# A change to a kernel

A Trainium2 kernel in Tile for eight cores. Each change is traced through the code before it is run; then its result is given, and at the end why.

## The inputs

From the reference program:

~~~python
D_MODEL = 1024
BATCH = 1
SEQ = 1024
DEPTH = 2
N_META = 16
BLOCK = 128
WINDOW = 128
A_HEADS = 8
A_KV_HEADS = 2
A_HEAD_DIM = 64
A_WIDTH = A_HEADS * A_HEAD_DIM
B_HEADS = 8
B_NOPE_DIM = 64
B_ROPE_DIM = 32
B_V_DIM = 64
B_WIDTH = B_HEADS * B_V_DIM
Q_LORA_RANK = 256
KV_LORA_RANK = 128
MIX_WIDTH = A_WIDTH + B_WIDTH
IN_SIZES = (A_WIDTH, A_KV_HEADS * A_HEAD_DIM, A_KV_HEADS * A_HEAD_DIM, A_WIDTH,
            Q_LORA_RANK, KV_LORA_RANK, B_ROPE_DIM, B_WIDTH)
IN_WIDTH = 2 * A_WIDTH + 2 * A_KV_HEADS * A_HEAD_DIM + Q_LORA_RANK + KV_LORA_RANK + B_ROPE_DIM + B_WIDTH
N_BUCKETS = 32
MAX_DISTANCE = 128
ROPE_THETA = 10000.0
EPS = 1e-6
kernel_name = "hymba_swa_mla_hybrid_encoder"
_drawn_inputs = setup_float32
def setup_float32(seed: int = 0) -> dict:
    key = jax.random.key(0)
    ks = jax.random.split(key, 16)
    f32 = jnp.float32
    nrm = lambda k, s, sc: jax.random.normal(k, s, f32) * sc
    gain = lambda k, s: 1.0 + 0.1 * jax.random.normal(k, s, f32)
    return {
        "x": nrm(ks[0], (BATCH, SEQ, D_MODEL), 1.0),
        "meta_tokens": nrm(ks[1], (N_META, D_MODEL), 1.0),
        "rel_bias_table": nrm(ks[2], (N_BUCKETS, A_HEADS), 0.5),
        "norm_in": gain(ks[3], (DEPTH, D_MODEL)),
        "w_in": nrm(ks[4], (DEPTH, D_MODEL, IN_WIDTH), D_MODEL ** -0.5),
        "sink_a": nrm(ks[5], (DEPTH, A_HEADS), 0.5),
        "norm_q_lat": gain(ks[6], (DEPTH, Q_LORA_RANK)),
        "w_uq": nrm(ks[7], (DEPTH, Q_LORA_RANK, B_HEADS * (B_NOPE_DIM + B_ROPE_DIM)), Q_LORA_RANK ** -0.5),
        "norm_kv_lat": gain(ks[8], (DEPTH, KV_LORA_RANK)),
        "w_ukv": nrm(ks[9], (DEPTH, KV_LORA_RANK, B_HEADS * (B_NOPE_DIM + B_V_DIM)), KV_LORA_RANK ** -0.5),
        "norm_out_a": gain(ks[10], (DEPTH, A_WIDTH)),
        "norm_out_b": gain(ks[11], (DEPTH, B_WIDTH)),
        "w_out": nrm(ks[12], (DEPTH, MIX_WIDTH, D_MODEL), MIX_WIDTH ** -0.5),
        "norm_final": gain(ks[13], (D_MODEL,)),
    }
def setup_float32(seed=0):
    import zlib
    import numpy as np
    out = dict(_drawn_inputs(seed))
    spreads = {}
    factors = {'sink_a': 8.0}
    for name, (base, spread) in spreads.items():
        noise = np.random.default_rng([zlib.crc32(name.encode()), seed]).standard_normal(out[name].shape)
        drawn = base * np.exp(spread * noise) if base else spread * noise
        out[name] = __import__('jax').numpy.asarray(drawn.astype(out[name].dtype))
    for name, factor in factors.items():
        out[name] = (out[name] * factor).astype(out[name].dtype)
    return out
def setup_inputs():
    return {k: jnp.asarray(v).astype(jnp.bfloat16) for k, v in setup_float32(0).items()}
~~~

## The kernel

This version passes the check below. Parts that the changes do not touch are left out, as marked.

~~~python
import numpy as np
import ml_dtypes
import concourse.bass as bass
from concourse import mybir
BF = mybir.dt.bfloat16
F32 = mybir.dt.float32
I32 = mybir.dt.int32
ET = mybir.EngineType
AF = mybir.ActivationFunctionType
OP = mybir.AluOpType
AX = mybir.AxisListType
ALL = [list(range(8))]
EPS = 1e-6
CORES = ("core_a", "core_b", "hbm")
NEG = -30000.0
SEG2 = 400
SEG3 = SEG2 + 511
NVEC = SEG3 + 256
BUCKET_STARTS = [0, 1, 2, 3, 4, 5, 6, 7, 8, 12, 16, 23, 32, 46, 64, 91]
def input_shard_spec():
    return {
        "x": (None, CORES, None),
        "meta_tokens": (CORES, None),
        "w_uq": (None, None, CORES),
        "w_ukv": (None, None, CORES),
    }
def _bucket(rel):
    n = abs(rel)
    b = max(i for i, s in enumerate(BUCKET_STARTS) if n >= s)
    return b + (16 if rel > 0 else 0)
def _onehot():
    m = np.zeros((33, NVEC), np.float32)
    for x in range(SEG2):
        m[_bucket(x - SEG2), x] = 1.0
    for x in range(511):
        rel = x - 255
        if abs(rel) <= 128:
            m[_bucket(rel), SEG2 + x] = 1.0
        else:
            m[32, SEG2 + x] = 1.0
    m[32, SEG3:] = 1.0
    return m.astype(ml_dtypes.bfloat16)
def _perms():
    m = np.zeros((128, 264), np.float32)
    m[:, 0:128] = np.eye(128)
    m[:, 128:256] = np.fliplr(np.eye(128))
    for p in range(8):
        m[p, 256 + (p ^ 1)] = 1.0
    return m.astype(ml_dtypes.bfloat16)
def _rope(scale):
    half = 16
    freqs = (10000.0 ** (-np.arange(half, dtype=np.float32) / half)).astype(np.float32)
    pos = np.zeros((8, 130), np.float32)
    for r in range(8):
        pos[r, :128] = 16 + 128 * r + np.arange(128)
        pos[r, 128:] = 2 * r + np.arange(2)
    ang = pos.reshape(1, -1) * freqs[:, None]
    c, s = np.cos(ang), np.sin(ang)
    return (np.concatenate([c, c, -s, s], 0) * scale).astype(np.float32)
class Op:
    def __init__(self, ways, deps, new, use, at, tail):
        self.ways, self.deps, self.new, self.use, self.at, self.tail = ways, list(deps), new, use, at, tail
        self.end = None
class Order:
    BUFS = {"pa": 4, "ps": 3, "pv": 1}
    def __init__(self, alloc):
        self.alloc, self.ops, self.tiles, self.users = alloc, [], {}, {}
        self.queue = {t: [] for t in self.BUFS}
    def op(self, eng, dur, fn, deps=(), new=None, use=(), at=0, tail=0, alt=None):
        o = Op([(eng, dur, fn)] + ([alt] if alt else []), deps, new, use, at, tail)
        self.ops.append(o)
        for k in tuple(use) + ((new[0],) if new else ()):
            self.users.setdefault(k, []).append(o)
        return o
    def emit(self, o, way, end=0.0):
        if o.new:
            self.tiles[o.new[0]] = self.alloc(o.new[1])
            self.queue[o.new[1]].append(o.new[0])
        way[2]()
        o.eng, o.end = way[0], end
    def now(self, *ops):
        for o in ops:
            self.emit(o, o.ways[0])
    @staticmethod
    def lat(a, b):
        return 200 if a == "PE" and b != "PE" else 0 if a == b == "PE" else 130
    def run(self):
        todo = [o for o in self.ops if o.end is None]
        prio = {}
        after = {}
        for o in self.ops:
            for d in o.deps:
                after.setdefault(d, []).append(o)
        def rank(o):
            if o not in prio:
                prio[o] = o.ways[0][1] + max([o.tail] + [rank(n) + self.lat(o.ways[0][0], n.ways[0][0]) for n in after.get(o, ())])
            return prio[o]
        for o in todo:
            rank(o)
        free = {"PE": 0, "ACT": 0, "DVE": 0, "POOL": 0}
        while todo:
            best = []
            for o in todo:
                if any(d.end is None for d in o.deps):
                    continue
                prev = []
                if o.new:
                    q = self.queue[o.new[1]]
                    nb = self.BUFS[o.new[1]]
                    if len(q) >= nb:
                        prev = self.users[q[-nb]]
                        if any(u.end is None for u in prev):
                            continue
                for w in o.ways:
                    t = max([free[w[0]], o.at] + [d.end + self.lat(d.eng, w[0]) for d in list(o.deps) + prev])
                    best.append((t, t + w[1], o, w))
            first = min(b[0] for b in best)
            t, end, o, w = max((b for b in best if b[0] <= first + 60), key=lambda b: (prio[b[2]], -b[1]))
            alt = min((b for b in best if b[2] is o), key=lambda b: b[1])
            t, end, o, w = alt
            self.emit(o, w, end)
            free[w[0]] = end
            todo.remove(o)
        return max(free.values())
def kernel(tc, ins, outs):
    nc = tc.nc
    out = outs[0]
    from contextlib import ExitStack
    with ExitStack() as ctx:
        cst = ctx.enter_context(tc.sbuf_pool(name="cst", bufs=1))
        wk = ctx.enter_context(tc.sbuf_pool(name="wk", bufs=2))
        w1 = ctx.enter_context(tc.sbuf_pool(name="w1", bufs=1))
        wop = ctx.enter_context(tc.sbuf_pool(name="wop", bufs=2))
        wcp = ctx.enter_context(tc.sbuf_pool(name="wcp", bufs=4))
        sm = ctx.enter_context(tc.sbuf_pool(name="sm", bufs=4))
        psp = ctx.enter_context(tc.psum_pool(name="psp", bufs=2))
        drp = ctx.enter_context(tc.tile_pool(name="drp", bufs=1, space=bass.MemoryType.DRAM))
        ctx.enter_context(tc.manual_schedule())
        def PS(tag):
            return psp.tile([128, 512], F32, name=tag, tag=tag, bufs={"pa": 4, "ps": 3, "pv": 1}[tag])
        nc.scalar.preload_act_table_set("natural_log_exp_and_others")
        def open_layer():
            b = {}
            b["GK"] = w1.tile([128, 8, 130], BF, name="GK", tag="GK")
            b["GQ"] = w1.tile([128, 8, 260], BF, name="GQ", tag="GQ")
            b["KA"] = KA0
            b["YR"] = w1.tile([128, 8, 64], BF, name="YR", tag="YR")
            b["YBm"] = w1.tile([64, 8, 2], BF, name="YBm", tag="YBm")
            cm = tc.collective(replica_groups=ALL, shared_outs=[b["GK"][:], b["GQ"][:], b["KA"][64:128], KV[:, 1:9], b["YR"][:], b["YBm"][:]], sems=5)
            b["cm"] = cm
            b["cc"] = cm.__enter__()
            return b
        KV = cst.tile([128, 10, 260], BF, name="KV")
        KA0 = cst.tile([128, 8, 130], BF, name="KA0")
        bufs0 = open_layer()
        pid_g = nc.gpsimd.partition_id()
        ident_d = nc.inline_tensor(_perms(), name="ident_c")
        oneh_d = nc.inline_tensor(_onehot(), name="onehot_c")
        ropeq_d = nc.inline_tensor(_rope(96.0 ** -0.5), name="ropeq_c")
        ropek_d = nc.inline_tensor(_rope(1.0), name="ropek_c")
        cid = cst.tile([128, 264], BF, name="cid")
        nc.sync.dma_start(out=cid[:], in_=ident_d[:, :])
        ident, flip, swap2 = cid[:, 0:128], cid[:, 128:256], cid[:, 256:264]
        gr = cst.tile([16, 128], BF, name="gr")
        nc.sync.dma_start(out=gr[:], in_=ins["norm_in"].rearrange("l (k p) -> (l k) p", p=128))
        x_sb = cst.tile([128, 1024], BF, name="x_sb")
        nc.sync.dma_start(out=x_sb[:], in_=ins["x"][0])
        m_sb = cst.tile([2, 1024], BF, name="m_sb")
        nc.sync.dma_start(out=m_sb[:], in_=ins["meta_tokens"][:, :])
        wA, wB, wC, wD, wE, wO = {}, {}, {}, {}, {}, {}
        dmas = {}
        eng = nc.sync
        def load_a(l):
            w = ins["w_in"][l].rearrange("(k p) c -> p k c", p=128)
            wA[l] = cst.tile([128, 8, 448], BF, name=f"wA{l}")
            dmas["A", l] = [eng.dma_start(out=wA[l][:, 0:4, 0:416], in_=w[:, 0:4, 1280:1696]),
                            eng.dma_start(out=wA[l][:, 4:8, 0:416], in_=w[:, 4:8, 1280:1696])]
        def swap_a(l):
            e = nc.vector if l == 0 else nc.gpsimd
            e.tensor_copy(wA[l][:, :, 416:432], wA[l][:, :, 400:416])
            e.tensor_copy(wA[l][:, :, 432:448], wA[l][:, :, 384:400])
        def load_x(l, store, key, c0, c1, nm):
            w = ins["w_in"][l].rearrange("(k p) c -> p k c", p=128)
            store[l] = (cst.tile([128, 8, c1 - c0], BF, name=f"{nm}{l}") if key == "B" else
                        wcp.tile([128, 8, 512], BF, name=f"{nm}{l}", tag="wcde"))
            dmas[key, l] = [eng.dma_start(out=store[l][:, 0:4], in_=w[:, 0:4, c0:c1]),
                            eng.dma_start(out=store[l][:, 4:8], in_=w[:, 4:8, c0:c1])]
        def load_o(l):
            w = ins["w_out"][l].rearrange("(e p) d -> p e d", p=128)
            wO[l] = wop.tile([128, 8, 1024], BF, name=f"wO{l}", tag="wO")
            dmas["O", l] = [eng.dma_start(out=wO[l][:, 2 * i:2 * i + 2], in_=w[:, 2 * i:2 * i + 2]) for i in range(4)]
        def after(insts, other):
            for i in insts:
                tc.add_manual_dep(i.ins, other.ins.name,
                                  mybir.DependencyInfo(mybir.DependencyClass.Sync, mybir.DependencyReason.DATA),
                                  reason="keep the DMA queues clear for an exchange")
        load_a(0)
        pid_s = nc.sync.partition_id()
        ropek = cst.tile([128, 130], F32, name="ropek")
        nc.sync.dma_start(out=ropek[64:128, :], in_=ropek_d[:, bass.ds(pid_s * 130, 130)])
        load_x(0, wB, "B", 512, 768, "wB")
        wuq, wukv = {}, {}
        wuq_raw = cst.tile([128, 2, 2, 96], BF, name="wuq_raw")
        wukv_raw = cst.tile([128, 2, 128], BF, name="wukv_raw")
        nc.sync.dma_start(out=wukv_raw[:], in_=ins["w_ukv"].rearrange("l p c -> p l c"))
        nc.sync.dma_start(out=wuq_raw[:], in_=ins["w_uq"].rearrange("l (k p) c -> p l k c", p=128))
        ropeq = cst.tile([128, 8, 130], F32, name="ropeq")
        nc.sync.dma_start(out=ropeq[64:128], in_=ropeq_d[:, :].rearrange("p (r t) -> p r t", r=8))
        oneh = w1.tile([33, NVEC], BF, name="oneh", tag="ez")
        nc.sync.dma_start(out=oneh[:], in_=oneh_d[:, :])
        load_x(0, wC, "C", 0, 512, "wC")
        gr2 = cst.tile([22, 128], BF, name="gr2")
        for nm, r0, r1 in (("norm_q_lat", 0, 4), ("norm_kv_lat", 4, 6), ("norm_out_a", 6, 14), ("norm_out_b", 14, 22)):
            nc.gpsimd.dma_start(out=gr2[r0:r1, :], in_=ins[nm].rearrange("l (k p) -> (l k) p", p=128))
        tab = cst.tile([33, 8], BF, name="tab")
        nc.vector.memset(tab[32:33, :], NEG)
        nc.gpsimd.dma_start(out=tab[0:32, :], in_=ins["rel_bias_table"][:, :])
        snk_b = cst.tile([128, 2, 8], BF, name="snk_b")
        snkm_b = cst.tile([8, 2, 2], BF, name="snkm_b")
# ... lines 220 to 224 left out
        ones = cst.tile([128, 128], BF, name="ones")
        twos = cst.tile([128, 128], BF, name="twos")
        nc.vector.memset(ones[:], 1.0)
        warm = cst.tile([128, 512], BF, name="warm")
        nc.vector.memset(warm[:], 0.5)
        def warm_up(n, tag="pv"):
            ps = PS(tag)
            for _ in range(n):
                nc.tensor.matmul(ps[:, :], lhsT=ones[:], rhs=warm[:], start=True, stop=True)
        warm_up(7)
        nc.vector.memset(twos[:], 2.0)
        gin_t = cst.tile([128, 16], F32, name="gin_t")
# ... lines 237 to 240 left out
        h0 = cst.tile([128, 8, 130], F32, name="h0")
        u0 = wk.tile([128, 8, 130], BF, name="u", tag="u")
        sq0 = w1.tile([128, 8, 130], BF, name="sq", tag="sq")
# ... lines 244 to 261 left out
        KMt = cst.tile([128, 128], BF, name="KMt")
        nc.gpsimd.memset(KMt[:], 0.0)
        VA = cst.tile([128, 9, 128], BF, name="VA")
        kband = cst.tile([128, 402], BF, name="kband")
        nc.gpsimd.memset(kband[:, 400:402], 0.0)
        QM = cst.tile([128, 2, 8], BF, name="QM")
        QA = cst.tile([128, 8, 130], BF, name="QA")
        nc.gpsimd.memset(QA[64:128, 0:4], 0.0)
        nc.gpsimd.memset(QA[0:64, 4:8], 0.0)
        km = cst.tile([128, 146], BF, name="km")
        nc.gpsimd.memset(km[:, 144:146], 0.0)
        swap_a(0)
        lim = cst.tile([1, 1], F32, name="lim")
# ... lines 275 to 278 left out
        gall = cst.tile([128, 22], F32, name="gall")
        gam = cst.tile([128, 2, 8], BF, name="gam")
        def small_weights():
            g2 = PS("pa")
            nc.tensor.matmul(g2[:, 0:22], lhsT=gr2[:], rhs=ident[0:22, 0:22], start=True, stop=True)
            nc.scalar.copy(gall[:], g2[:, 0:22])
            for l in range(2):
                wuq[l] = cst.tile([128, 2, 128], BF, name=f"wuq{l}")
                wukv[l] = cst.tile([128, 128], BF, name=f"wukv{l}")
            scale_weights(0)
        def scale_weights(l):
            gq_ = gall[:, 0:4].rearrange("p (l k) -> p l k", l=2)
            nc.gpsimd.tensor_scalar_mul(wukv[l][:], wukv_raw[:, l], gall[:, 4 + l:5 + l])
            for k in range(2):
                nc.gpsimd.tensor_scalar_mul(wuq[l][:, k, 0:96], wuq_raw[:, l, k, :], gq_[:, l, k:k + 1])
            nc.gpsimd.tensor_copy(wuq[l][:, :, 96:112], wuq[l][:, :, 80:96])
            nc.gpsimd.tensor_copy(wuq[l][:, :, 112:128], wuq[l][:, :, 64:80])
            if l == 0:
                return
            for part in range(2):
                nc.gpsimd.tensor_copy(gam[:, :, part * 4:part * 4 + 4],
                                      gall[:, 6 + part * 8:14 + part * 8].rearrange("p (l k) -> p l k", l=2))
        bias = cst.tile([128, 8, 402], BF, name="bias")
        biasm = cst.tile([8, 2, 146], BF, name="biasm")
        def bias_vec():
            vec_d = drp.tile([8, NVEC], BF, name="vec_d")
            vec = w1.tile([8, NVEC], BF, name="vec", tag="P")
            for i, c0 in enumerate(range(0, NVEC, 512)):
                c1 = min(NVEC, c0 + 512)
                ps = PS("pa")
                nc.tensor.matmul(ps[0:8, 0:c1 - c0], lhsT=tab[:], rhs=oneh[:, c0:c1], start=True, stop=True)
                (nc.scalar.copy if i == 0 else nc.vector.tensor_copy)(vec[:, c0:c1], ps[0:8, 0:c1 - c0])
            return vec_d, vec
        def bias_tables(vec_d, vec):
            d = [nc.sync.dma_start(out=vec_d[:], in_=vec[:])]
            vt = vec_d[:, :].tensor
            def toep(off, np_, width):
                return bass.AP(vt, off, [[1, np_], [NVEC, 8], [1, width]])
            off_prev = (pid_s == 0) * (SEG3 - SEG2) + SEG2
            off_next = (pid_s == 7) * (SEG3 - SEG2 - 256) + (SEG2 + 256)
            off_meta = (SEG2 - 143) - ((pid_s >= 1) + (pid_s >= 2)) * 128
            nc.sync.dma_start(out=bias[:, :, 16:144], in_=toep(off_prev, 128, 128))
            nc.sync.dma_start(out=bias[:, :, 144:272], in_=toep(SEG2 + 128, 128, 128))
            nc.sync.dma_start(out=bias[:, :, 272:400], in_=toep(off_next, 128, 128))
            nc.sync.dma_start(out=bias[:, :, 0:16], in_=toep(off_meta, 128, 16))
            for hh in range(4):
                off = (SEG2 + 254 + hh * NVEC) - pid_s * 2
                nc.sync.dma_start(out=biasm[hh * 2:hh * 2 + 2, :, 0:144], in_=bass.AP(vt, off, [[1, 2], [4 * NVEC, 2], [1, 144]]))
            return d
        def rsq(out_ap, in_ap, scale, tmp, eps=EPS):
            nc.scalar.activation(tmp, in_ap, AF.Ln, bias=eps, scale=scale)
            nc.scalar.activation(out_ap, tmp, AF.Exp, scale=-0.5)
        def layer(l, u, sq, last, b):
            T = 128 if last else 130
            cc, GK, GQ, KA, YR, YBm = b["cc"], b["GK"], b["GQ"], b["KA"], b["YR"], b["YBm"]
            s1, s2, s3, s4, s5 = cc.sems
            psC = PS("pa")
            for j in range(3):
# ... lines 337 to 339 left out
            csq = wk.tile([128, 3, 130], BF, name="csq", tag="csq")
# ... lines 341 to 344 left out
            r = wk.tile([128, 130], F32, name="r", tag="r")
            tmp = wk.tile([128, 130], F32, name="tmp", tag="tmp")
            rsq(r[:], psM[:, 0:130], 1.0 / 1024, tmp[:])
            ee = wk.tile([128, 130], F32, name="ee", tag="ee")
# ... lines 349 to 356 left out
            csr = wk.tile([128, 130], F32, name="csr", tag="csr")
            v = w1.tile([128, 2, 130], F32, name="v", tag="v")
            f = w1.tile([128, 2, 130], F32, name="f", tag="f")
            krt = wk.tile([128, 130], F32, name="krt", tag="krt")
            kr = wk.tile([128, 130], BF, name="kr", tag="kr")
            r8 = wk.tile([128, 130], F32, name="r8", tag="r8")
# ... lines 363 to 368 left out
            mine = w1.tile([128, 3, 130], BF, name="mine", tag="mine")
            nc.vector.tensor_tensor(mine[:, 2], psC[:, 260:390], f[:, 1], op=OP.mult)
            nc.vector.tensor_tensor(kr[96:128], krt[64:96], krt[96:128], op=OP.add)
            inc1 = cc.remote_dma_broadcast_einops(GK[:], mine[:, 2], remote_sem=s1, repeat="R p f -> S p R f")
            inc1 += cc.remote_dma_broadcast_einops(KA[64:128], kr[64:128, :], remote_sem=s1, repeat="R p f -> S p R f")
            sent = nc.vector.tensor_tensor(mine[:, 0:2], psC[:, 0:260].rearrange("p (a t) -> p a t", t=130),
                                           f[:, 0:1, :].broadcast_to([128, 2, 130]), op=OP.mult)
            inc5 = cc.remote_dma_broadcast_einops(GQ[:], mine[:, 0:2].rearrange("p a t -> p (a t)"), remote_sem=s5,
                                                  repeat="R p f -> S p R f")
            if l == 0:
                small_weights()
# ... lines 380 to 384 left out
            mine2 = w1.tile([128, 2, 130], BF, name="mine2", tag="mine2")
            nc.vector.tensor_tensor(mine2[:], psK[:, 0:260].rearrange("p (a t) -> p a t", t=130),
                                    r[:].unsqueeze(1).broadcast_to([128, 2, 130]), op=OP.mult)
            inc2 = cc.remote_dma_broadcast_einops(KV[:, 1:9], mine2[:].rearrange("p a t -> p (a t)"), remote_sem=s2,
                                                  repeat="R p f -> S p R f")
            if l == 0:
                after(bias_tables(*bias_vec()), sent)
# ... lines 392 to 395 left out
            QB = w1.tile([128, 8, 130], BF, name="QB", tag="QB")
            qm = w1.tile([128, 16], BF, name="qm", tag="qm")
            nmx = w1.tile([128, 8], F32, name="nmx", tag="nmx")
            cc.wait_inc(s1, inc1, acquire=[GK[:], KA[64:128]])
            for g0 in (0, 2):
                ps = PS("pa")
# ... lines 402 to 411 left out
            YG = w1.tile([128, 8, T], BF, name="YG", tag="YG")
            ysq = w1.tile([128, 8, T], BF, name="ysq", tag="ysq")
            ry = w1.tile([128, 2, T], F32, name="ry", tag="ry")
            tmy = w1.tile([128, 2, T], F32, name="tmy", tag="tmy")
            z = w1.tile([128, 8, T], BF, name="z", tag="z")
            ez = w1.tile([128, 8, T], F32, name="ez", tag="ez")
            gate = w1.tile([128, 8, T], BF, name="gate", tag="gate")
# ... lines 419 to 426 left out
                    def mm(j, key=key, g0=g0):
                        c = (g0 + j) % 4 * 128
                        for k in range(8):
                            nc.tensor.matmul(tile[key][:, j * T:(j + 1) * T], lhsT=wt[:, k, c:c + 128], rhs=u[:, k, 0:T],
                                             start=(k == 0), stop=(k == 7))
# ... lines 432 to 448 left out
            gm = w1.tile([128, 16], BF, name="gm", tag="gm")
            nc.gpsimd.tensor_copy(gm[:].rearrange("p (a t) -> p a t", t=2), GK[:, :, 128:130])
            grp = ((0, 3), (3, 6), (6, 8))
            def prep_k(i):
                s0, s1_ = grp[i]
                n = s1_ - s0
                ps = PS("ps")
                nc.tensor.matmul(ps[:, 0:n * 130], lhsT=wukv[l][:], rhs=GK[:, s0:s1_, :], start=True, stop=True)
                nc.scalar.copy(KA[0:64, s0:s1_, :], ps[0:64, 0:n * 130].rearrange("p (a t) -> p a t", t=130))
            def prep_q(i):
                s0, s1_ = grp[i]
                n = s1_ - s0
                ps = PS("ps")
                for k in range(2):
                    nc.tensor.matmul(ps[:, 0:n * 130], lhsT=wuq[l][:, k, :], rhs=GQ[:, s0:s1_, k * 130:(k + 1) * 130],
                                     start=(k == 0), stop=(k == 1))
                p3 = ps[:, 0:n * 130].rearrange("p (a t) -> p a t", t=130)
                nc.vector.tensor_tensor(QB[64:128, s0:s1_, :], p3[64:128], ropeq[64:128, s0:s1_, :], op=OP.mult)
                nc.scalar.activation(QB[0:64, s0:s1_, :], p3[0:64], AF.Copy, scale=96.0 ** -0.5)
            def prep_v():
                ps = PS("pa")
                for s in range(8):
                    nc.tensor.matmul(ps[:, s * 64:(s + 1) * 64], lhsT=GK[:, s, 0:128], rhs=wukv[l][:, 64:128], start=True, stop=True)
                nc.scalar.copy(VA[:, 0:8, 0:64], ps[:, 0:512].rearrange("p (a t) -> p a t", t=64))
                ps = PS("pa")
                nc.tensor.matmul(ps[0:16, 0:64], lhsT=gm[:], rhs=wukv[l][:, 64:128], start=True, stop=True)
                nc.scalar.copy(VA[0:16, 8, 0:64], ps[0:16, 0:64])
            sqb = w1.tile([128, 2, 1040], BF, name="sqb", tag="sqb")
            nrm = {}
            def norms(i, np_):
                if not nrm:
                    nrm["ps"] = PS("pv")
                for c in range(10):
                    nc.tensor.matmul(nrm["ps"][0:104, i * 10 + c:i * 10 + c + 1], lhsT=sqb[0:np_, i, c * 104:(c + 1) * 104],
                                     rhs=ones[0:np_, 0:1], start=True, stop=True)
            def squares_k():
                kf = KA[0:96].rearrange("p a t -> p (a t)")
                nc.vector.tensor_tensor(sqb[0:96, 0], kf, kf, op=OP.mult)
            def squares_q():
                qf = QB[:].rearrange("p a t -> p (a t)")
                nc.vector.tensor_tensor(sqb[:, 1, 0:780], qf[:, 0:780], qf[:, 0:780], op=OP.mult)
                nc.scalar.activation(sqb[:, 1, 780:1040], qf[:, 780:1040], AF.Square)
            def largest():
                mx = wk.tile([104, 2], BF, name="mx", tag="mx")
                nc.vector.tensor_reduce(mx[:], nrm["ps"][0:104, 0:20].rearrange("p (a t) -> p a t", a=2), axis=AX.X, op=OP.max)
                ps = PS("pv")
                for i in range(2):
                    nc.tensor.matmul(ps[0:1, i * 104:(i + 1) * 104], lhsT=mx[:, i:i + 1], rhs=ident[0:104, 0:104], start=True, stop=True)
                big = sm.tile([1, 2], F32, name="big", tag="big")
                nc.vector.tensor_reduce(big[:], ps[0:1, 0:208].rearrange("p (a t) -> p a t", a=2), axis=AX.X, op=OP.max)
                flag = sm.tile([1, 1], I32, name="flag", tag="flag")
                nc.vector.scalar_tensor_tensor(flag[:], big[:, 0:1], big[:, 1:2], lim[:], op0=OP.mult, op1=OP.is_gt)
                return flag
            def band():
                cc.wait_inc(s2, inc2, acquire=[KV[:, 1:9]])
                vband = w1.tile([128, 400], BF, name="vband", tag="vband")
                for dst, o in ((kband, 0), (vband, 130)):
# ... lines 506 to 509 left out
                if not last:
                    vm = w1.tile([128, 144], BF, name="vm", tag="vm")
# ... lines 512 to 517 left out
            def meta_cols():
                nc.gpsimd.tensor_copy(KMt[:, 0:16].rearrange("p (a t) -> p a t", t=2), KA[:, :, 128:130])
                if not last:
                    nc.gpsimd.tensor_copy(qm[:].rearrange("p (a t) -> p a t", t=2), QB[:, :, 128:130])
            YN = w1.tile([128, 8, 64], BF, name="YN", tag="YN")
            YTm = w1.tile([64, 8, 2], BF, name="YTm", tag="YTm")
            PTs = {}
            def latent():
                Vs, Fs, Es = {}, [], {}
                for c in range(4):
                    for p in range(5):
# ... lines 529 to 531 left out
                        def s_(c=c, js=js, key=key):
                            for i, j in enumerate(js):
                                kk = KA[:, j, 0:128] if j < 8 else KMt[:, :]
                                nc.tensor.matmul(tile[key][:, i * 256:(i + 1) * 256], lhsT=kk, rhs=QB[:, 2 * c:2 * c + 2, 0:128],
                                                 start=True, stop=True)
                        def e_(c=c, p=p, js=js, n=n, key=key):
                            if p == 0:
                                PTs[c] = wk.tile([128, 9, 256], BF, name="PT", tag="PT")
                            nc.scalar.activation(PTs[c][:, js[0]:js[0] + n, :], tile[key][:, 0:n * 256].rearrange("p (a t) -> p a t", t=256),
                                                 AF.Exp)
                        def v_(c=c, js=js):
                            for j in js:
                                for i in range(2):
                                    nc.tensor.matmul(tile[f"v{c}"][:, i * 65:i * 65 + 65], lhsT=PTs[c][:, j, i * 128:(i + 1) * 128],
                                                     rhs=VA[:, j, 0:65], start=(j == 0 and i == 0), stop=(j == 8), skip_group_check=True)
# ... lines 547 to 551 left out
                    def f_(c=c):
                        p3 = tile[f"v{c}"][:, 0:130].rearrange("p (a t) -> p a t", t=65)
                        rc = wk.tile([128, 2], F32, name="rc", tag="rc")
                        nc.vector.reciprocal(rc[:], p3[:, :, 64])
                        sch.fin = nc.vector.tensor_tensor(YN[:, 2 * c:2 * c + 2, :], p3[:, :, 0:64],
                                                          rc[:].unsqueeze(2).broadcast_to([128, 2, 64]), op=OP.mult)
                    Fs.append(op("DVE", 410, f_, deps=[Vs[c, 4]], use=(f"v{c}",), tail=2500))
            def b_meta():
                PTq = w1.tile([128, 9, 16], BF, name="PTq", tag="PTq")
                rq = sm.tile([64, 16], F32, name="rq", tag="rq")
                def m1():
                    for j in range(9):
                        kk = KA[:, j, 0:128] if j < 8 else KMt[:, :]
                        nc.tensor.matmul(tile["bm"][:, j * 16:(j + 1) * 16], lhsT=kk, rhs=qm[:], start=True, stop=True)
                def m2():
                    for j in range(9):
                        nc.tensor.matmul(tile["bo"][:, 0:16], lhsT=VA[:, j, :], rhs=PTq[:, j, :], start=(j == 0), stop=(j == 8))
# ... lines 569 to 576 left out
            YA = w1.tile([128, 4, 130], BF, name="YA", tag="YA")
            P = w1.tile([128, 8, 402], BF, name="P", tag="P")
            den = w1.tile([128, 8], F32, name="den", tag="den")
            rden = w1.tile([128, 8], F32, name="rden", tag="rden")
            V2 = w1.tile([100, 4, 2, 2, 64], BF, name="V2", tag="V2")
            def both(fn):
                return fn(nc.vector.tensor_copy), fn(nc.scalar.copy)
            def window():
                def vals():
                    for i in range(4):
                        nc.tensor.matmul(tile["av"][0:100, i * 128:(i + 1) * 128], lhsT=vband[:, i * 100:(i + 1) * 100], rhs=ident,
                                         start=True, stop=True)
# ... lines 589 to 593 left out
                for kv in range(2):
# ... lines 595 to 598 left out
                        def lg(h=h, key=key):
                            ps = tile[key]
                            nc.tensor.matmul(ps[:, 0:401], lhsT=QA[:, h, 0:128], rhs=kband[:, 0:401], start=True, stop=False)
                            nc.tensor.matmul(ps[:, 0:401], lhsT=flip, rhs=bias[:, h, 0:401], start=False, stop=True)
# ... lines 603 to 608 left out
                    dg = wk.tile([128, 4, 128], BF, name="dg", tag="dg")
                    PTA = wk.tile([100, 4, 4, 128], BF, name="PTA", tag="PTA")
# ... lines 611 to 614 left out
                    for hh in range(4):
                        h, key = kv * 4 + hh, f"t{kv * 4 + hh}"
                        def tr(h=h, hh=hh, key=key, dg=dg):
                            for i in range(4):
                                nc.tensor.matmul(tile[key][0:100, i * 128:(i + 1) * 128], lhsT=P[:, h, i * 100:(i + 1) * 100], rhs=dg[:, hh, :],
                                                 start=True, stop=True)
                        to = op("PE", 264, tr, deps=[dgo], new=(key, "pa"))
                        d, a = both(lambda cp, hh=hh, key=key, PTA=PTA: lambda: cp(
                            PTA[:, :, hh, :], tile[key][0:100, :].rearrange("p (a t) -> p a t", t=128)))
                        cps.append(op("DVE", 598, d, deps=[to], use=(key,), alt=("ACT", 478, a)))
                    def pv(kv=kv, PTA=PTA):
                        for i in range(4):
                            nc.tensor.matmul(tile[f"p{kv}"][:, :], lhsT=V2[:, i, kv].rearrange("p a b -> p (a b)"),
                                             rhs=PTA[:, i].rearrange("p a t -> p (a t)"), start=(i == 0), stop=(i == 3))
# ... lines 629 to 636 left out
            def a_meta():
                VM = w1.tile([72, 2, 2, 2, 64], BF, name="VM", tag="VM")
                nmm = sm.tile([8, 2], F32, name="nmm", tag="nmm")
                dm = sm.tile([8, 2], F32, name="dm", tag="dm")
                Pm = wk.tile([8, 2, 146], BF, name="Pm", tag="Pm")
                dgm = wk.tile([8, 2, 8], BF, name="dgm", tag="dgm")
                PTm = wk.tile([72, 2, 2, 8], BF, name="PTm", tag="PTm")
                def vals():
                    for i in range(2):
                        nc.tensor.matmul(tile["mv"][0:72, i * 128:(i + 1) * 128], lhsT=vm[:, i * 72:(i + 1) * 72], rhs=ident, start=True, stop=True)
                def lg():
                    for kv in range(2):
                        o = slice(kv * 146, kv * 146 + 145)
                        nc.tensor.matmul(tile["ml"][0:8, o], lhsT=QM[:, kv, :], rhs=km[:, 0:145], start=True, stop=False)
                        nc.tensor.matmul(tile["ml"][0:8, o], lhsT=swap2[0:8, :], rhs=biasm[:, kv, 0:145], start=False, stop=True)
                def ex():
                    for kv in range(2):
                        nc.scalar.activation(Pm[:, kv, 0:145], tile["ml"][0:8, kv * 146:kv * 146 + 145], AF.Exp, bias=nmm[:, kv:kv + 1],
                                             accum_out=dm[:, kv:kv + 1])
                def dg_():
                    nc.vector.reciprocal(dm[:], dm[:])
                    for kv in range(2):
                        nc.vector.tensor_scalar_mul(dgm[:, kv, :], ident[0:8, 0:8], dm[:, kv:kv + 1])
                def tr():
                    for kv in range(2):
                        for i in range(2):
                            o = (kv * 2 + i) * 8
                            nc.tensor.matmul(tile["mt"][0:72, o:o + 8], lhsT=Pm[:, kv, i * 72:(i + 1) * 72], rhs=dgm[:, kv, :], start=True, stop=True)
                def pv():
                    for kv in range(2):
                        for i in range(2):
                            nc.tensor.matmul(tile["mp"][:, kv * 8:kv * 8 + 8], lhsT=VM[:, i, kv].rearrange("p a b -> p (a b)"), rhs=PTm[:, kv, i, :],
                                             start=(i == 0), stop=(i == 1))
                def ya():
                    for kv in range(2):
                        for par in range(2):
                            pr = slice(par * 64, par * 64 + 64)
                            nc.vector.tensor_copy(YA[pr, kv * 2:kv * 2 + 2, 128:130],
                                                  tile["mp"][pr, kv * 8:kv * 8 + 8].rearrange("p (a e t) -> p a e t", e=2, t=2)[:, :, par, :])
# ... lines 676 to 681 left out
                    nmm[:], tile["ml"][0:8, 0:292].rearrange("p (a t) -> p a t", t=146)[:, :, 0:145], axis=AX.X, op=OP.max, negate=True),
                    deps=[l1], use=("ml",))
                l3 = op("ACT", 716, ex, deps=[l2], use=("ml",))
                l4 = op("DVE", 420, dg_, deps=[l3])
                l5 = op("PE", 100, tr, deps=[l4], new=("mt", "pa"))
                l6 = op("DVE", 98, lambda: nc.vector.tensor_copy(PTm[:], tile["mt"][0:72, 0:32].rearrange("p (a b c) -> p a b c", a=2, b=2)),
                        deps=[l5], use=("mt",))
                l7 = op("PE", 100, pv, deps=[l6, v3], new=("mp", "pa"))
                return [op("DVE", 276, ya, deps=[l7], use=("mp",))]
            def a_norm(ys, gated):
                Y = YA[:, :, 0:T]
                def nm():
                    for i in range(4):
                        nc.tensor.matmul(tile["an"][:, 0:T], lhsT=ones[:], rhs=ysq[:, i, :], start=(i == 0), stop=(i == 3))
                o1 = op("DVE", 340, lambda: nc.vector.tensor_tensor(ysq[:, 0:4, :], Y, Y, op=OP.mult), deps=ys)
                o2 = op("DVE", 340, lambda: nc.vector.tensor_tensor(YG[:, 0:4, :], Y, gate[:, 0:4], op=OP.mult), deps=ys + [gated])
                o3 = op("PE", 268, nm, deps=[o1], new=("an", "pa"))
                o4 = op("ACT", 160, lambda: nc.scalar.activation(tmy[:, 0, :], tile["an"][:, 0:T], AF.Ln, bias=EPS, scale=1.0 / 512),
                        deps=[o3], use=("an",))
                o5 = op("ACT", 202, lambda: nc.scalar.activation(ry[:, 0, :], tmy[:, 0, :], AF.Exp, scale=-0.5), deps=[o4])
                op("DVE", 610, lambda: nc.vector.tensor_tensor(YG[:, 0:4, :], YG[:, 0:4, :], ry[:, 0:1, :].broadcast_to([128, 4, T]), op=OP.mult),
                   deps=[o2, o5])
            mm0, z0, rest0 = gates(0, 0 if last else 2500)
            mm1, z1, rest1 = gates(1, 0 if last else 5500)
            for i in range(3):
                prep_k(i)
            prep_v()
            squares_k()
            if last:
                sch.now(*mm0[0:3])
            else:
                warm_up(3, "pa")
                norms(0, 96)
            cc.wait_inc(s5, inc5, acquire=[GQ[:]])
            for i in range(3):
                prep_q(i)
            squares_q()
            meta_cols()
            vband, vm = band()
            if last:
                sch.now(z0[0], mm0[3], z0[1], *rest0[0:3])
                norms(0, 96)
                norms(1, 128)
                sch.now(mm1[0])
                flag = largest()
                sch.now(*rest0[3:5], mm1[1], mm1[2])
            else:
                warm_up(4, "pa")
                norms(1, 128)
                flag = largest()
                warm_up(4, "pa")
                scale_weights(1)
            unsafe = nc.values_load(flag[0:1, 0:1], engines=(ET.PE, ET.Activation, ET.DVE))
            with tc.If(unsafe != 0):
                nc.vector.tensor_tensor(QB[64:96], QB[64:96], QB[96:128], op=OP.add)
                nc.vector.memset(QB[96:128], 0.0)
                nc.vector.memset(KA[96:128], 0.0)
                nc.vector.memset(KA[96:97], 1.0)
                nc.vector.memset(KMt[96:128, 0:16], 0.0)
                nc.vector.memset(KMt[96:97, 0:16], 1.0)
                if not last:
                    nc.vector.tensor_tensor(qm[64:96], qm[64:96], qm[96:128], op=OP.add)
                    nc.vector.memset(qm[96:128], 0.0)
                mxa = w1.tile([128, 3], F32, name="mxa", tag="mxa")
                nm = w1.tile([128, 1], BF, name="nm", tag="nm")
                for t in range(8 if last else 9):
                    nq = 128 if t < 8 else 16
                    q, row = (QB[0:96, t, 0:128], QB[96:97, t, 0:128]) if t < 8 else (qm[0:96], qm[96:97])
                    for i in range(3):
                        ps = PS("ps")
                        n = 512 if i < 2 else 16
                        kk = KA[0:96, 4 * i:4 * i + 4, 0:128] if i < 2 else KMt[0:96, 0:16]
                        nc.tensor.matmul(ps[0:nq, 0:n], lhsT=q, rhs=kk, start=True, stop=True)
                        nc.vector.reduce_max(mxa[0:nq, i:i + 1], ps[0:nq, 0:n], axis=AX.X)
                    nc.vector.tensor_reduce(nm[0:nq], mxa[0:nq, :], axis=AX.X, op=OP.max, negate=True)
                    ps = PS("ps")
                    nc.tensor.matmul(ps[:, 0:nq], lhsT=nm[0:nq].broadcast_to([nq, 128]), rhs=ident[0:nq, 0:nq], start=True, stop=True)
                    nc.scalar.copy(row, ps[96:97, 0:nq])
            latent()
            if not last:
                b_meta()
            ys = window()
            if not last:
                ys += a_meta()
            a_norm(ys, rest0[5])
            sch.run()
            fin = sch.fin
            if not last:
                inc4 = cc.remote_dma_broadcast_einops(YBm[:], YTm[:], remote_sem=s4, rearrange="R p S t -> S p R t")
            inc3 = cc.remote_dma_broadcast_einops(YR[:], YN[:], remote_sem=s3, rearrange="R p S f -> S p R f")
            if l == 0:
                load_a(1)
                load_x(1, wB, "B", 512, 768, "wB")
                load_x(1, wC, "C", 0, 512, "wC")
                load_x(1, wD, "D", 768, 1280, "wD")
                load_x(1, wE, "E", 1696, 2208, "wE")
            else:
                load_o(1)
                after(dmas["O", 1], sent)
            if not last:
                cc.wait_inc(s4, inc4, acquire=[YBm[:]])
            cc.wait_inc(s3, inc3, acquire=[YR[:]])
            b["cm"].__exit__(None, None, None)
            def norm_b():
                ssq = sm.tile([128, 2], F32, name="ssq", tag="ssq")
                junk2 = wk.tile([128, 256], BF, name="junk2", tag="junk2")
                nc.scalar.activation(ysq[:, 4:6, 0:128], YR[:, 0:4].rearrange("p (a e) f -> p a (e f)", e=2), AF.Square, accum_out=ssq[:, 0:1])
                half = YR[:, 4:8].rearrange("p a f -> p (a f)")
                nc.vector.scalar_tensor_tensor(junk2[:], half, 1.0, half,
                                               op0=OP.mult, op1=OP.mult, accum_out=ssq[:, 1:2])
                here = nc.vector.tensor_scalar(ssq[:, 1:2], ssq[:, 1:2], 1.0 / 512, EPS, op0=OP.mult, op1=OP.add)
                if not last:
                    after(dmas["D", 1], here)
                rsq(ssq[:, 0:1], ssq[:, 0:1], 1.0 / 512, ssq[:, 0:1], eps=ssq[:, 1:2])
                dgb = wk.tile([128, 128], BF, name="dgb", tag="dgb")
                nc.vector.tensor_scalar_mul(dgb[:], ident, ssq[:, 0:1])
                warm_up(2, "pa")
                ps = PS("pa")
                for i in range(4):
                    nc.tensor.matmul(ps[:, i * 128:(i + 1) * 128], lhsT=YR[:, 2 * i:2 * i + 2, :].rearrange("p a f -> p (a f)"), rhs=dgb[:],
                                     start=True, stop=True)
                if not last:
                    norm_bm()
                warm_up(3, "pa")
                nc.vector.tensor_tensor(YG[:, 4:8, 0:128], ps[:, :].rearrange("p (a t) -> p a t", t=128), gate[:, 4:8, 0:128], op=OP.mult)
            if not last:
                YBx = w1.tile([128, 4, 2], BF, name="YBx", tag="YBx")
                for par_ in range(2):
                    nc.gpsimd.tensor_copy(YBx[par_ * 64:par_ * 64 + 64], YBm[:].rearrange("p (a e) t -> p a e t", e=2)[:, :, par_, :])
            def norm_bm():
                sq_, n = ysq[:, 4:8, 128:130], 2
                nc.vector.tensor_tensor(sq_, YBx[:], YBx[:], op=OP.mult)
                nc.vector.tensor_tensor(YG[:, 4:8, 128:130], YBx[:], gate[:, 4:8, 128:130], op=OP.mult)
                ps = PS("pa")
                for i in range(4):
                    nc.tensor.matmul(ps[:, 0:n], lhsT=ones[:], rhs=sq_[:, i, :], start=(i == 0), stop=(i == 3))
                rsq(ry[:, 1, 128:130], ps[:, 0:n], 1.0 / 512, tmy[:, 1, 128:130])
                nc.vector.tensor_tensor(YG[:, 4:8, 128:130], YG[:, 4:8, 128:130], ry[:, 1:2, 128:130].broadcast_to([128, 4, n]), op=OP.mult)
            return YG, norm_b
        YG, norm_b = layer(0, u0, sq0, False, bufs0)
        u1 = wk.tile([128, 8, 130], BF, name="u", tag="u")
        sq1 = w1.tile([128, 8, 130], BF, name="sq", tag="sq")
        hb = cst.tile([128, 8, 128], BF, name="hb")
        swap_a(1)
        pso = [PS("ps") for _ in range(3)]
        def out0(mt, lhsT, rhs, c0, n, **kw):
            o = mt % 3 * 130 + c0
            nc.tensor.matmul(pso[mt // 3][:, o:o + n], lhsT=lhsT, rhs=rhs, skip_group_check=True, **kw)
        for mt in range(8):
            cs = slice(mt * 128, (mt + 1) * 128)
            out0(mt, x_sb[:, cs], ident, 0, 128, start=(mt % 3 == 0), stop=False)
            out0(mt, m_sb[0:2, cs], ident[0:2, 0:2], 128, 2, start=False, stop=False)
        for mt in range(8):
            for e in range(4):
                out0(mt, wO[0][:, e, mt * 128:(mt + 1) * 128], YG[:, e, :], 0, 130, start=False, stop=False)
        norm_b()
        for b in range(3):
            ms = slice(3 * b, min(8, 3 * b + 3))
            for mt in range(ms.start, ms.stop):
                for e in range(4, 8):
                    out0(mt, wO[0][:, e, mt * 128:(mt + 1) * 128], YG[:, e, :], 0, 130, start=False, stop=(e == 7))
            n = ms.stop - ms.start
            p3 = pso[b][:, 0:n * 130].rearrange("p (a t) -> p a t", t=130)
            nc.vector.tensor_tensor(u1[:, ms, :], p3, gin[:, 1, ms].unsqueeze(2).broadcast_to([128, n, 130]), op=OP.mult)
            nc.scalar.activation(sq1[:, ms, :], p3, AF.Square)
        for b in range(3):
            ms = slice(3 * b, min(8, 3 * b + 3))
            p3 = pso[b][:, 0:(ms.stop - ms.start) * 130].rearrange("p (a t) -> p a t", t=130)
            nc.vector.tensor_copy(hb[:, ms, :], p3[:, :, 0:128])
        bufs1 = open_layer()
        YG, norm_b = layer(1, u1, sq1, True, bufs1)
        gfin = w1.tile([128, 1024], BF, name="gfin", tag="ez")
        gf = ins["norm_final"][:]
        nc.sync.dma_start(out=gfin[:], in_=bass.AP(gf.tensor, gf.offset, [[0, 128], [1, 1024]]))
        pf = [PS("ps"), PS("ps")]
        sq2 = cst.tile([128, 2], F32, name="sq2")
        junk = w1.tile([128, 512], BF, name="junk", tag="VM")
        for hf in range(2):
            for k in range(4):
                nc.tensor.matmul(pf[hf][:, k * 128:(k + 1) * 128], lhsT=hb[:, hf * 4 + k, :], rhs=ident, start=(k == 0), stop=False,
                                 skip_group_check=True)
            for e in range(4):
                nc.tensor.matmul(pf[hf][:, :], lhsT=YG[:, e, :], rhs=wO[1][:, e, hf * 512:(hf + 1) * 512], start=False, stop=False,
                                 skip_group_check=True)
        norm_b()
        for hf in range(2):
            for e in range(4, 8):
                nc.tensor.matmul(pf[hf][:, :], lhsT=YG[:, e, :], rhs=wO[1][:, e, hf * 512:(hf + 1) * 512], start=False, stop=(e == 7),
                                 skip_group_check=True)
            nc.scalar.activation(junk[:], pf[hf][:, :], AF.Square, accum_out=sq2[:, hf:hf + 1])
        rf = cst.tile([128, 1], F32, name="rf")
        nc.vector.tensor_tensor(rf[:], sq2[:, 0:1], sq2[:, 1:2], op=OP.add)
        rsq(rf[:], rf[:], 1.0 / 1024, rf[:])
        of = w1.tile([128, 1024], BF, name="of", tag="P")
        for hf in range(2):
            nc.vector.scalar_tensor_tensor(of[:, hf * 512:(hf + 1) * 512], pf[hf][:, :], rf[:, 0:1], gfin[:, hf * 512:(hf + 1) * 512],
                                           op0=OP.mult, op1=OP.mult)
        FO = wop.tile([128, 8, 1024], BF, name="FO", tag="wO")
        with tc.collective(replica_groups=ALL, shared_outs=[FO[:]], sems=1) as cc:
            (s4,) = cc.sems
            inc = cc.remote_dma_broadcast_einops(FO[:], of[:], remote_sem=s4, repeat="R p f -> S p R f")
            cc.wait_inc(s4, inc, acquire=[FO[:]])
        for i in range(2):
            nc.sync.dma_start(
                out=out[0, i * 512:(i + 1) * 512, :].rearrange("(r p) f -> p r f", p=128), in_=FO[:, 4 * i:4 * i + 4, :])
~~~

## The check

Each version is built for the chip and then run in the instruction-level simulator with its race detector on. The run must end, and the outputs must be finite and agree with the reference within bounds. A version can fail by a data race, a semaphore race, a deadlock, NaN or inf, wrong values, a read of memory that it has not written, or a refusal by the build. The simulator fills memory that was never written with NaN and refuses most reads of bytes that still belong to an earlier tile. Tile gives a tile its slot at its first write; tiles of one tag take their slots in the order in which the code first writes them, while other ready work may be reordered; a deadlock over slots is found when the kernel is built.

## Change 1, to the kernel above

~~~diff
--- before.py
+++ after.py
@@ -2,6 +2,7 @@
 import ml_dtypes
 import concourse.bass as bass
 from concourse import mybir
+from concourse.replica_groups import get_cc_xor_peer_info
 BF = mybir.dt.bfloat16
 F32 = mybir.dt.float32
 I32 = mybir.dt.int32
@@ -879,8 +880,15 @@
         FO = wop.tile([128, 8, 1024], BF, name="FO", tag="wO")
         with tc.collective(replica_groups=ALL, shared_outs=[FO[:]], sems=1) as cc:
             (s4,) = cc.sems
-            inc = cc.remote_dma_broadcast_einops(FO[:], of[:], remote_sem=s4, repeat="R p f -> S p R f")
-            cc.wait_inc(s4, inc, acquire=[FO[:]])
-        for i in range(2):
-            nc.sync.dma_start(
-                out=out[0, i * 512:(i + 1) * 512, :].rearrange("(r p) f -> p r f", p=128), in_=FO[:, 4 * i:4 * i + 4, :])
+            for arm in tc.SwitchCoreId([ET.Pool], n=256):
+                rank, base = arm.logical % 8, arm.logical - arm.logical % 8
+                to = get_cc_xor_peer_info(arm.logical, rank, node_id_4=arm.node_id_4)
+                cc.remote_dma(FO[:, rank, :], of[:], remote_sem=s4, pid=to.peer_pid, routing_id=to.peer_routing_id,
+                              dma_engine_mask=to.peer_dma_mask)
+                if rank == 0:
+                    inc = sum(get_cc_xor_peer_info(base + i, i, node_id_4=arm.node_id_4).peer_dma_mask.bit_count() for i in range(8))
+                    cc.wait_inc(s4, inc, acquire=[FO[:]])
+        with tc.If(pid_s == 0):
+            for i in range(2):
+                nc.sync.dma_start(
+                    out=out[0, i * 512:(i + 1) * 512, :].rearrange("(r p) f -> p r f", p=128), in_=FO[:, 4 * i:4 * i + 4, :])
~~~

### Trace

1. The diff, hunk by hunk.
 - Hunk 1 imports `get_cc_xor_peer_info`. It touches no memory.
 - Hunk 2a removes `remote_dma_broadcast_einops(FO[:], of[:], ...)` and the unconditional `cc.wait_inc(s4, inc, ...)`. It adds a `tc.SwitchCoreId([ET.Pool], n=256)` loop with one `cc.remote_dma` per arm, from `of` ([128, 1024] bf16) to `FO[:, rank, :]`. The wait stands only in arms with `rank == 0`.
 - Hunk 2b puts the two output DMAs, which read `FO[:, 4*i:4*i+4, :]`, under `tc.If(pid_s == 0)`. Pools, tags and PSUM are unchanged.

2. The destination of each send. The call is `get_cc_xor_peer_info(arm.logical, rank, ...)` with `rank = arm.logical % 8`.
 - Arm 0: rank 0, peer 0 xor 0 = 0.
 - Arm 3: rank 3, peer 3 xor 3 = 0.
 - Arm 7: rank 7, peer 7 xor 7 = 0.
 - Arm 13, if taken: rank 5, base 8, peer 13 xor 5 = 8, the first core of its group.
 
 By the helper's name every sender targets the first core of its group of eight. Core 0's send is to itself.

3. Do the eight writes overlap in core 0's FO? Sender r writes `FO[:, r, :]`, which is 1024 bf16 or 2048 bytes per partition, at byte r*2048. Slot 0 covers 0 to 2047, slot 3 covers 6144 to 8191, and slot 7 covers 14336 to 16383. The slices are disjoint and fill all 16384 bytes per partition. The old form `R p f -> S p R f` put source R in slot R, so the layout is the same. Destination rows are named once each, so no order between senders is needed.

4. Shapes of one send: `FO[:, rank, :]` is [128, 1024] with partitions in dim 0, and `of[:]` is [128, 1024] of the same dtype. No cast and no accumulation is asked for, and both sides are SBUF, which DMA can reach. The operands are legal.

5. The count on s4. For core 0, `base` is 0, and `inc` sums the bit count of the `peer_dma_mask` for `(base + i, i)`, i = 0 to 7. Sender i passes the mask from `(arm.logical, rank)`, and with `arm.logical = base + i` those are the same arguments. Thus the sum contains exactly one term per send, the self-send included. Could a partial arrival satisfy the wait? The Trainium skill's DMA page says participating engines post increments as they finish, and that only the full count shows that all data landed. The wait asks for the full sum, and in this collective s4 carries only these eight sends, one per sender, so no second transfer of this collective can fill the count. What one mask bit contributes is library behaviour not printed; the expression treats it as one, consistently with the skill's +1 per participating engine.

6. Could the other seven cores hang? Their arms have no wait on s4 and no sender targets them, so nothing is awaited that never comes. Core 0's wait depends on sends that each of the other arms issues unconditionally. The local send of core 0 precedes its own wait in the arm. No cycle appears.

7. Is FO's storage free on core 0 before a remote write? FO has tag "wO" in `wop` with `bufs=2`. The order is `wO[0]`, `wO[1]`, FO, so FO reuses the slot of `wO[0]`, last read by the layer-0 output matmuls. The cover is `tc.collective(..., shared_outs=[FO[:]], sems=1)`, with `replica_groups=ALL`, and it still surrounds the sends. All sends are still inside that context, so the handover of the slot to remote writers remains where it was. How the collective routes its ready signals for a many-to-one pattern is not shown; the unchanged declaration names all eight cores.

8. Does `of` exist before the sends? Both halves are written by `scalar_tensor_tensor` on VectorE, columns 0 to 511 and 512 to 1023, before the switch. Tile tracks `of` as the DMA source and supplies the semaphore. Nothing later writes the tag "P" slot that `of` holds, so the source stays intact.

9. Does the output DMA follow the wait? On core 0 the Pool arm acquires `FO[:]`, and the reads come later on the sync queue. Issue on separate engines gives no order by itself, but Tile orders the accesses by the acquire on FO. Both blocks are scheduling units, so the If follows the switch through that dependency.

10. Is the condition available on the engine that uses it? `pid_s = nc.sync.partition_id()` lives on the sync engine, and the block holds only `nc.sync.dma_start`. `(pid_s == 0)` is already formed in `bias_tables`. In a run of eight cores `pid_s` is 0 to 7, since `pos_id` style indexing `pid_s * 130` reaches an array of 8*130 columns. Core 0 of step 2 is therefore the core that enters the block.

11. A correction of wording in step 10: the indexed array is the `_rope(1.0)` constant, whose width is 8*130 = 1040. The conclusion stands.

12. What of the other cores' `out`? Previously each core received the full FO and wrote all 1024 rows. Now cores 1 to 7 write nothing to their `out`. If every core's copy were compared, unwritten bytes would show as NaN. The check speaks of the outputs agreeing with the reference, without saying from which core they are taken. This cannot be closed from the code: there is no output shard declaration, only `input_shard_spec`. A replicated result taken from the first core would be complete: i = 0 writes rows 0 to 511 from slots 0 to 3, and i = 1 writes rows 512 to 1023 from slots 4 to 7.

13. Does the cut in traffic introduce a memory conflict? Non-root cores' FO receives nothing and is read by nothing, since their If is not entered. No DMA transpose is printed in flight with these remote writes, so the crossbar hazard of the Trainium skill's hang page does not arise in printed lines.

14. Weighing. Addresses, count, slot reuse and ordering close on the first core. The riskiest new access is core 0's read of FO, closed by `cc.wait_inc(s4, inc, acquire=[FO[:]])` with the full sum. The open risk is the seven unwritten `out` copies, which would give NaN if compared; next comes the builder's acceptance of a wait in only some arms. The forecast is a narrow pass.

Verdict before the run: it passes the check (chance of passing: 54 in 100).

### Result

The version passed the check.

## Why change 1 passed

A near version read memory that it had not written, or went out of bounds:

~~~text
concourse.bass_interp.WorkerFailure: Worker process crashed during simulation: 2 (exit code 1), 3 (exit code 1), 4 (exit code 1), 5 (exit code 1), 6 (exit code 1)
Worker 2 raised RuntimeError: Attempt to read data for sbuf tensor FO_2086 (id: 184) accessed memory that's potentially conflicting with
- wO0_383 (line 191, id: 65)
(The other workers' errors are in this exception's `raised`, and on stderr.)
~~~

From that version to this one:

~~~diff
--- before.py
+++ after.py
@@ -889,5 +889,6 @@
                     inc = sum(get_cc_xor_peer_info(base + i, i, node_id_4=arm.node_id_4).peer_dma_mask.bit_count() for i in range(8))
                     cc.wait_inc(s4, inc, acquire=[FO[:]])
-        for i in range(2):
-            nc.sync.dma_start(
-                out=out[0, i * 512:(i + 1) * 512, :].rearrange("(r p) f -> p r f", p=128), in_=FO[:, 4 * i:4 * i + 4, :])
+        with tc.If(pid_s == 0):
+            for i in range(2):
+                nc.sync.dma_start(
+                    out=out[0, i * 512:(i + 1) * 512, :].rearrange("(r p) f -> p r f", p=128), in_=FO[:, 4 * i:4 * i + 4, :])
~~~

The change turns an all-to-all into eight sends to the first core, so only that core's FO is filled. It could most easily have broken at the output DMAs. On the other seven cores FO is an unwritten tile in the "wO" slot that held `wO[0]`: `wop` has `bufs=2`, and FO comes after `wO[0]` and `wO[1]`.

The near version left those DMAs unguarded. Its message names worker 2 reading FO_2086 over bytes still belonging to `wO0_383`, and lists workers 2 to 6; worker 1, which receives the rows, is not listed, and neither are workers 7 and 8, so the list alone does not clear worker 1. The only lines that differ put the DMAs under `with tc.If(pid_s == 0):`, so cores that receive nothing read nothing. The check gives the rule: most reads of bytes that still belong to an earlier tile are refused.

On core 0, `cc.wait_inc(s4, inc, acquire=[FO[:]])` executes nothing by itself. It makes later reads of FO wait. After the join a dependent waits for the largest count over the arms, which is the full `inc`, summed over the same eight masks that the senders pass. The eight slices `FO[:, rank, :]` fill all 16384 bytes per partition. The other arms are padded to the count, so the end of the kernel does not hang there.

On a chip. No chip run of this version is shown, and a pass in the simulator leaves that open.

The trace in hindsight. The forecast was right. Step 13 holds the deciding fact, that the other cores' FO is "read by nothing, since their If is not entered"; step 14 instead names core 0's read as the riskiest access and omits this one. Step 9 is loose in "On core 0 the Pool arm acquires `FO[:]`": `wait_inc` executes nothing there, and the later FO read carries the wait, for the largest count after the join. Its conclusion, that Tile orders the reads by the acquire, is true. Step 6 likewise speaks of "its own wait in the arm", though no wait runs in it. Its reason for the other seven cores is also false: the count announced in one arm holds for all of them after the join and is waited for at the end of the kernel, and they do not hang because the join pads their arms up to it, not because they have no wait on s4. The result settles step 12's doubt: seven unwritten `out` copies do not fail this check. It also settles step 14's doubt about a wait in only some arms. The peer and count reading in steps 2 and 5 rested on an unprinted helper.

To carry over. When an all-to-all send is narrowed to one receiver, check that every later read of the landing tile is confined to that receiver, since on the other cores, where nothing else writes the tile, its slot still holds an earlier tile's bytes or memory that was never written.
